# A change to a kernel

A Trainium2 kernel in Tile. Each change is traced through the code before it is run; then its result is given, and at the end why.

## The inputs

From the reference program:

~~~python
D_MODEL = 1024
BATCH = 1
SEQ = 2048
DEPTH = 1
HG_HEADS = 8
HG_DK = 128
HG_DV = D_MODEL // HG_HEADS
HG_CHUNK = 64
RET_HEADS = 8
RET_DV = D_MODEL // RET_HEADS
RET_DK = RET_DV // 2
RET_CHUNK = 128
ROPE_BASE = 10000.0
EPS = 1e-6
HG_Q = HG_HEADS * HG_DK
HG_V = HG_HEADS * HG_DV
RET_Q = RET_HEADS * RET_DK
RET_V = RET_HEADS * RET_DV
SPLITS = [HG_Q, HG_Q, HG_V, HG_V, RET_Q, RET_Q, RET_V, RET_V, D_MODEL, D_MODEL]
D_IN = sum(SPLITS)
kernel_name = "hybrid_hgrn2_retention_gated_block"
_drawn_inputs = setup_inputs
def setup_inputs(seed: int = 0) -> dict:
    key = jax.random.key(seed)
    ks = jax.random.split(key, 12)
    f32 = jnp.float32
    x = jax.random.normal(ks[0], (BATCH, SEQ, D_MODEL), f32)
    c = jax.random.normal(ks[1], (BATCH, D_MODEL), f32)
    norm_g = 1.0 + 0.05 * jax.random.normal(ks[2], (DEPTH, D_MODEL), f32)
    w_ada = 0.5 * D_MODEL ** -0.5 * jax.random.normal(ks[3], (DEPTH, D_MODEL, 3 * D_MODEL), f32)
    b_ada = 0.02 * jax.random.normal(ks[4], (DEPTH, 3 * D_MODEL), f32)
    w_in = D_MODEL ** -0.5 * jax.random.normal(ks[5], (DEPTH, D_MODEL, D_IN), f32)
    hg_lb_logits = 0.5 * jax.random.normal(ks[6], (DEPTH + 1, HG_Q), f32)
    hg_norm_g = 1.0 + 0.05 * jax.random.normal(ks[7], (DEPTH, HG_V), f32)
    ret_norm_g = 1.0 + 0.05 * jax.random.normal(ks[8], (DEPTH, RET_V), f32)
    w_out = D_MODEL ** -0.5 * jax.random.normal(ks[9], (DEPTH, D_MODEL, D_MODEL), f32)
    final_g = 1.0 + 0.05 * jax.random.normal(ks[10], (D_MODEL,), f32)
    return {"x": x, "c": c, "norm_g": norm_g, "w_ada": w_ada, "b_ada": b_ada,
            "w_in": w_in, "hg_lb_logits": hg_lb_logits, "hg_norm_g": hg_norm_g,
            "ret_norm_g": ret_norm_g, "w_out": w_out, "final_g": final_g}
def setup_inputs(seed=0):
    import zlib
    import numpy as np
    out = dict(_drawn_inputs(seed))
    spreads = {}
    factors = {'norm_g': 4.096, 'b_ada': 3.833, 'hg_lb_logits': 8.0, 'hg_norm_g': 8.0, 'ret_norm_g': 8.0}
    for name, (base, spread) in spreads.items():
        noise = np.random.default_rng([zlib.crc32(name.encode()), seed]).standard_normal(out[name].shape)
        drawn = base * np.exp(spread * noise) if base else spread * noise
        out[name] = __import__('jax').numpy.asarray(drawn.astype(out[name].dtype))
    for name, factor in factors.items():
        out[name] = (out[name] * factor).astype(out[name].dtype)
    return out
~~~

## The kernel

This version passes the check below. Parts that the changes do not touch are left out, as marked.

~~~python
from contextlib import ExitStack, contextmanager
from itertools import chain
import concourse.bass as bass
import concourse.tile as tile
from concourse import mybir
from concourse.masks import make_identity
from concourse._compat import with_exitstack
F32 = mybir.dt.float32
F32R = mybir.dt.float32r
I32 = mybir.dt.int32
U8 = mybir.dt.uint8
AF = mybir.ActivationFunctionType
ALU = mybir.AluOpType
AX = mybir.AxisListType
PSUM = bass.MemoryType.PSUM
DRAM = bass.MemoryType.DRAM
EPS = 1e-6
D = 1024
L = 2048
P = 128
KT = D // P
H = 8
NP = H // 2
SB = 1024
NSB = L // SB
BLK = 512
NBLK = SB // BLK
CH = SB // P
NA = 28
# ... lines 30 to 57 stand in the diff
    nc = tc.nc
    V, S, G = nc.vector, nc.scalar, nc.gpsimd
    class InOrder:
        def matmul(self, **kw):
            return tc.keep_in_program_order(nc.tensor.matmul(**kw))
        def transpose(self, **kw):
            return tc.keep_in_program_order(nc.tensor.transpose(**kw))
    PE = InOrder()
    cpool = ctx.enter_context(tc.tile_pool(name="cpool", bufs=1))
    apool = ctx.enter_context(tc.tile_pool(name="apool", bufs=1))
    wpool = ctx.enter_context(tc.tile_pool(name="wpool", bufs=1))
    upool = ctx.enter_context(tc.tile_pool(name="upool", bufs=1))
    dpool = ctx.enter_context(tc.tile_pool(name="dpool", bufs=1, space=DRAM))
    pp = ctx.enter_context(tc.tile_pool(name="pp", bufs=1, space=PSUM))
    small = {"o": 2, "lv": 1, "x0": 1, "x1": 1, "v": 1}
    def bank(name, tag):
        return pp.tile([P, 512], F32, name=name, tag=tag, bufs=small[tag])
    def tmp(name, cols=512):
        return upool.tile([P, cols], F32, name=name, tag="tp", bufs=NTP)
    def dram(name, shape):
        return dpool.tile(shape, F32, name=name, tag=name)
    def const(name, shape, src, dt=F32):
# ... lines 80 to 83 left out
    def const_(name, shape, src, dt=F32):
# ... lines 85 to 87 left out
    NC = 4 * NBLK
# ... lines 89 to 96 left out
        G.tensor_copy(out=dmsk, in_=m32[:, 64:66].unsqueeze(1).broadcast_to([P, NC, 2]))
        for t, src in lates:
            nc.sync.dma_start(out=t, in_=src)
        V.tensor_scalar(out=epsx, in0=epsx, scalar1=float(P), scalar2=None, op0=ALU.mult)
        V.tensor_scalar(out=gnt, in0=gnt, scalar1=float(P) ** 0.5, scalar2=None, op0=ALU.mult)
    ident = cpool.tile([P, P], F32, name="ident", tag="ident")
# ... lines 103 to 108 left out
    xrows = []
    xwhere = [("f", 1)] + [("k", 2)] * 2 + [("q", 2)] * 2 + [("A", NA)] * 3
    for t in range(8):
        tag, bufs = xwhere[t]
        n = {"f": 2 * 513, "k": 1025, "q": 1024, "A": 1024}[tag]
        pool = apool if tag == "A" else upool
        xrows.append(pool.tile([P, n], F32, name=f"xrow{t}", tag=tag, bufs=bufs)[:, 0:1024])
# ... lines 116 to 118 left out
        load_rows(t)
    ng = const("ng", [P, KT], a["ng_t"])
    bad = const("bad", [P, 2 * KT], a["bada_t"])
# ... lines 122 to 127 stand in the diff
    V.tensor_scalar(out=bad[:, KT : 2 * KT], in0=bad[:, KT : 2 * KT], scalar1=1.0, scalar2=None, op0=ALU.add)
    def lower_bounds():
        lbt = tmp("lbt", 4 * H)
        V.tensor_tensor(out=lbt[:, 0:H], in0=lg[:, 0:H], in1=lg[:, H : 2 * H], op=ALU.max)
        V.tensor_tensor(out=lbt[:, H : 2 * H], in0=lg[:, 0:H], in1=lbt[:, 0:H], op=ALU.subtract)
        V.tensor_tensor(out=lbt[:, 2 * H : 3 * H], in0=lg[:, H : 2 * H], in1=lbt[:, 0:H], op=ALU.subtract)
        S.activation(out=lbt[:, H : 3 * H], in_=lbt[:, H : 3 * H], func=AF.Exp)
        V.tensor_tensor(out=lbt[:, 3 * H : 4 * H], in0=lbt[:, H : 2 * H], in1=lbt[:, 2 * H : 3 * H], op=ALU.add)
# ... lines 136 to 141 stand in the diff
            G.tensor_scalar(out=ss, in0=ss, scalar1=n * EPS, scalar2=None, op0=ALU.add)
        else:
            G.tensor_tensor(out=ss, in0=ss, in1=eps, op=ALU.add)
        G.tensor_tensor(out=dst, in0=ss, in1=mhalf.broadcast_to([P, w]), op=ALU.pow)
    epsx = const_("epsx", [P, H], a["epsx"])
# ... lines 147 to 156 stand in the diff
            self.lanes = []
            self.side = []
            self.late = []
# ... lines 160 to 180 left out
        def post(self, wait, fn):
            self.posts.append((self.now + wait, fn))
        def deliver(self, all_=False):
            some = False
            for x in list(self.posts):
                if all_ or x[0] <= self.now:
                    self.posts.remove(x)
                    x[1]()
                    some = True
            return some
# ... lines 191 to 221 left out
    bg = Background()
    held = {}
    def take(tag, cap):
        n = 0
        while held.get(tag, 0) >= cap:
            bg.force()
            n += 1
            if n > 400:
                raise RuntimeError(f"no {tag} is freed")
        if n:
            print("forced", tag, n)
        held[tag] = held.get(tag, 0) + 1
    def give(tag, n=1):
        held[tag] -= n
    combos = {}
    CNAMES = ("A11", "A12", "A22", "S1", "S3", "S2", "S4")
    def halves(t):
        return t[:, 0, :], t[:, 1, :]
    def a_tile(name):
        return halves(apool.tile([P, 2, 512], F32R, name=name, tag="A", bufs=NA))
    def split_into(t, src):
# ... lines 243 to 251 stand in the diff
        use("S3", h21)
        V.tensor_tensor(out=h11, in0=h22, in1=h11, op=ALU.subtract)
        use("S2", h11)
        V.tensor_tensor(out=h12, in0=h12, in1=h11, op=ALU.add)
        use("S4", h12)
    def resident(sb, j):
        def use(nm, src):
# ... lines 259 to 264 stand in the diff
        made = []
        for i in range(2):
            w = apool.tile([P, 1024], F32, name=f"wa{kt}_{i}", tag="A", bufs=NA)
# ... lines 268 to 270 left out
    def row_of_c():
        scb = apool.tile([P, 1024], F32, name="scb", tag="A", bufs=NA)
# ... lines 273 to 284 left out
    def ada(kt, ws, scb):
        m = mods[:, 2 * kt : 2 * kt + 2]
        for i in range(2):
            w = ws[i]
            V.tensor_tensor_reduce(
                out=w, in0=w, in1=scb, scale=1.0, scalar=bad[:, i * KT + kt : i * KT + kt + 1], op0=ALU.mult, op1=ALU.add,
                accum_out=m[:, i : i + 1],
            )
        V.scalar_tensor_tensor(
            out=m[:, 1:2], in0=m[:, 1:2], scalar=float(D) ** 0.5, in1=ng[:, kt : kt + 1], op0=ALU.mult, op1=ALU.mult
        )
        modp[kt], amul[kt] = m[:, 0:1], m[:, 1:2]
    def wsrc(q, b):
        kind, n = QUADS[q][1:]
        k, side = 2 * (b // 2), b % 2
        src, col = {
            "a": (lambda: a["w_a"][n // 2], 2 * (n % 2) + side),
            "v": (lambda: a["w_c"][n // 2], n % 2 + 2 * side),
            "b": (lambda: a["w_b"][n], side),
            "A": (lambda: a["w_d"][n], 2 * side),
            "B": (lambda: a["w_d"][n], 1 + 2 * side),
        }[kind]
# ... lines 307 to 313 stand in the diff
            self.parts = {}
# ... lines 315 to 330 stand in the diff
                nc.scalar.dma_start(out=as_src(t), in_=wsrc(q, {11: 0, 12: 2}.get(b, b)))
                self.nload += 1
        def have(self, q, b):
            while (q, b) not in self.raw:
                if not self.free:
                    raise RuntimeError(f"no weight tile for {QUADS[q]} {b}")
                self.load(0)
            return self.raw[q, b]
        def drop(self, q, b):
            del self.raw[q, b]
            self.free += 1
        def add(self, out, x, y):
            V.tensor_tensor(out=out, in0=x, in1=y, op=ALU.add)
        def split(self, t):
# ... lines 345 to 360 stand in the diff
                    y = [z.rearrange("p (k two h d) -> p two k h d", k=4, h=2, two=2) for z in t]
                    for two in range(2):
                        split_into([z[:, two] for z in y], x[:, two])
# ... lines 364 to 378 stand in the diff
        def pump(self, upto):
            while self.nsplit < min(upto, len(seq)):
                m, q = seq[self.nsplit]
                self.split(halves(wpool.tile([P, 2, 512], F32R, name=f"b{m}_{q}", tag="bw", bufs=NBW)))
    PRIO = 400
    W = Weights()
    ACOMBO = {1: "A11", 2: "A12", 3: "S4", 4: "A22", 5: "S1", 6: "S2", 7: "S3"}
    xb, yb, vb = {}, {}, {}
    def product_step(ps, m, q, j, first, last):
        sb = QUADS[q][0]
        at = combos[sb, ACOMBO[m], j]
        bt = W.parts[m, q]
        at_j = j % 2 * 2 + j // 2
        ls = [z[:, at_j * P : (at_j + 1) * P] for z in bt]
        for n, (x, y) in enumerate(((0, 0), (0, 1), (1, 0))):
            PE.matmul(
                out=ps, lhsT=ls[x], rhs=at[y], start=first and n == 0, stop=last and n == 2,
                skip_group_check=True,
            )
# ... lines 398 to 400 left out
        t = upool.tile([P, 512], F32, name=nm, tag="cc", bufs=NCC)
        S.activation(out=t, in_=ps, func=AF.Copy)
# ... lines 403 to 429 left out
    def xtag(q):
        return f"x{q % 2}"
# ... lines 432 to 449 left out
    hdone, rdone, vsent, rsent, usent, gsent, hfin = {}, {}, {}, {}, {}, {}, {}
    us = {}
    vd = {(h, sb): dram(f"vd{h}_{sb}", [SB, P]) for h in range(H) for sb in range(NSB)}
# ... lines 453 to 464 stand in the diff
            take_a(sb, n, ch, tb, z)
        elif kind == "v":
            take_v(sb, n, ch, tb, z)
        elif kind == "b":
            take_b(sb, n, ch, tb, z)
        else:
            take_g(sb, n, "AB".index(kind), ch, tb, z)
    def take_a(sb, h, ch, tb, z):
# ... lines 473 to 480 left out
            fkq[h, sb] = (f, k, q)
        f, k, q = fkq[h, sb]
# ... lines 483 to 493 stand in the diff
        if (ch, tb) == (0, 1):
            bg.lanes.append(tree(h, sb, f, k, q))
            bg.lanes.append(hgrn_out(h, sb))
    def take_v(sb, h, s, tb, z):
        y = tmp(f"vt{s}_{h}_{sb}_{tb}")
        V.transpose(out=y, in_=z)
        dst = (vdr[h // 2, sb][h % 2] if s else vd[h, sb])[tb * BLK : (tb + 1) * BLK, :]
        def store():
            for i in range(4):
                nc.sync.dma_start(
                    out=dst[:, 32 * i : 32 * i + 32].rearrange("(b a) j -> a b j", a=32),
# ... lines 505 to 511 stand in the diff
    def tables():
        for i, nm in enumerate(("cos", "sin")):
            x, y = tmp(f"tab{i}"), tmp(f"tabt{i}")
# ... lines 515 to 526 left out
    def load_rot(q, tb):
        b = QUADS[q][0] * NBLK + tb
        ct, sn = tmp(f"ct{q}_{tb}"), tmp(f"sn{q}_{tb}")
        sl = slice(b * BLK, (b + 1) * BLK)
        nc.sync.dma_start(out=ct, in_=lin[0, :, sl].unsqueeze(0).broadcast_to([4, 32, BLK]))
        for two in range(2):
            nc.sync.dma_start(
                out=sn[64 * two : 64 * two + 64, :], in_=lin[1 + two, :, sl].unsqueeze(0).broadcast_to([2, 32, BLK])
            )
        rots[tb] = ct, sn
    def take_b(sb, p, s, tb, z):
        b = sb * NBLK + tb
        nm = f"{s}_{p}_{b}"
        ct, sn = rots[tb]
        sw = tmp(f"sw{nm}")
        r = tmp(f"ro{nm}") if (s, tb) == (0, 1) else z
        V.tensor_tensor(out=sw[64:128, :], in0=z[0:64, :], in1=sn[0:64, :], op=ALU.mult)
# ... lines 544 to 566 stand in the diff
        n = 0
        while usent.get((s, h, b), bg.now) > bg.now - 5.0:
            bg.force()
            n += 1
            if n > 400:
# ... lines 572 to 582 stand in the diff
        nm = f"{s}_{h}_{b}"
        if ch == 0:
            sg = tmp(f"sz{nm}")
# ... lines 586 to 593 left out
        else:
            S.activation(out=z, in_=z, func=AF.Sigmoid)
            if tb == 1:
                gpart[1] = z
# ... lines 598 to 606 stand in the diff
        else:
            m = half.pop((h, b))
            V.tensor_tensor(out=m, in0=m, in1=u, op=ALU.add)
# ... lines 610 to 616 stand in the diff
        NU = NBLK
        f0 = upool.tile([P, NU], F32, name=f"f0{nm}", tag="f0", bufs=2)
        V.tensor_copy(out=f0, in_=f[:, :, 0])
        kk = k[:, 0 : NU * 512]
# ... lines 621 to 623 left out
        V.tensor_tensor(out=qk0, in0=q16[:, :, 0], in1=k16[:, :, 0], op=ALU.mult)
# ... lines 625 to 629 left out
        for li in range(7):
# ... lines 631 to 698 left out
            if m == 8:
                for r0 in range(0, P, 32):
# ... lines 701 to 731 stand in the diff
        for i in range(n):
            S.activation(out=junk, in_=pos[i], func=AF.Square, accum_out=ss[:, i : i + 1])
# ... lines 734 to 746 stand in the diff
            nc.sync.dma_start(out=st, in_=std[h])
# ... lines 748 to 776 stand in the diff
                while True:
                    ahead(n)
                    if n in age and bg.now >= age[n] + 6.0:
# ... lines 780 to 782 left out
                po = bank(f"poh{h}_{gc}", "o")
                sl = slice(n * P, (n + 1) * P)
# ... lines 785 to 790 left out
                if gc == 0:
                    V.tensor_copy(out=st, in_=po[:, P : 2 * P])
                elif not last:
# ... lines 794 to 802 stand in the diff
                        hfin[h, sb] = True
                        hnext[0] = (h + 1) % H
# ... lines 805 to 809 left out
    hnext = [0]
    rnext = [(0, 0)]
    def retention(p, sb):
        h0 = 2 * p
        g0 = sb * CH
        while rnext[0] != (sb, p):
            yield True
        rs = upool.tile([P, P], F32, name=f"rs{p}_{sb}", tag="rs", bufs=1)
        if sb:
            nc.sync.dma_start(out=rs, in_=rstd_d[p])
        qks, kzs, vrs, scms, age, u = {}, {}, {}, {}, {}, {}
        rows = [slice(64 * j, 64 * j + 64) for j in range(2)]
        dT = upool.tile([P, 256], F32, name=f"dT{p}_{sb}", tag="dT", bufs=1)
        nc.sync.dma_start(out=dT, in_=a["dT"][:, h0 * P : (h0 + 2) * P])
        def fetch(n):
            g = g0 + n
            qks[n] = upool.tile([P, 2, P], F32, name=f"rqk{p}_{g}", tag="rqk", bufs=NQP)
            sl = slice(n * P, (n + 1) * P)
            nc.sync.dma_start(out=qks[n], in_=rd[p, sb][:, :, sl].rearrange("s p t -> p s t"))
# ... lines 829 to 838 stand in the diff
            while nf < CH and nf <= n + 1:
                b = sb * NBLK + nf // 4
# ... lines 841 to 843 left out
                fetch(nf)
                nf += 1
# ... lines 846 to 856 stand in the diff
            last = g == L // P - 1
# ... lines 858 to 863 stand in the diff
                vb_ = [vrs[m][:, j, :] for j in range(2)]
                po = bank(f"por{p}_{g}", "o")
                pos = [po[:, 0:P], pt[:, 1, P : 2 * P]]
# ... lines 867 to 871 left out
                if not last:
                    for j, r in enumerate(rows):
                        PE.matmul(out=x[r, :], lhsT=kzs[m][:, r], rhs=vb_[j], start=True, stop=True)
# ... lines 875 to 880 stand in the diff
                        out=rs, in0=rs, scalar=gC[:, p : p + 1], in1=x, op0=ALU.mult, op1=ALU.add
                    )
# ... lines 883 to 885 left out
                for j in range(2):
                    PE.matmul(
# ... lines 888 to 900 stand in the diff
                        nc.sync.dma_start(out=rstd_d[p], in_=rs)
            n += 1
# ... lines 903 to 905 left out
        for tb in range(NBLK):
            b = sb * NBLK + tb
            rb = upool.tile([P, 512], F32, name=f"rb{b}", tag="mu", bufs=4)
            for t in range(4):
                ss = upool.tile([P, 2], F32, name=f"xss{b}_{t}", tag="ss", bufs=4)
# ... lines 911 to 950 left out
    def change_h(sb):
        for nm in ("A12", "S1", "A11", "S4", "S2", "S3", "A22"):
            for j in range(4):
# ... lines 954 to 956 left out
                split_into(t, x)
                yield
# ... lines 959 to 973 stand in the diff
        def turned(tb, kt):
            ps = bank(f"xps{tb}_{kt}", ("lv", "v")[tb])
            for n in range(4):
# ... lines 977 to 1031 stand in the diff
        for kt in range(KT):
            w = tmp(f"wg{j}_{kt}")
            nc.sync.dma_start(out=w, in_=a["w_gate"][j, kt])
# ... lines 1035 to 1042 left out
        for _ in range(2):
            yield
        ps = bank(f"gps{j}", "lv")
        PE.matmul(out=ps, lhsT=ones, rhs=acc, start=True, stop=True)
# ... lines 1047 to 1054 stand in the diff
                nc.sync.dma_start(out=w, in_=a["w_o"][kt // 2, nh][:, kt % 2, :])
                t = wod[kt, nh] = a_tile(f"wo{kt}_{nh}")
                V.tensor_tensor(out=w, in0=w, in1=gate[nh], op=ALU.mult)
# ... lines 1058 to 1070 left out
    def out_half(t, nh):
        if nh == 0:
            xts[t] = apool.tile([P, 1024], F32, name=f"xo{t}", tag="A", bufs=NA)
            nc.sync.dma_start(out=xts[t], in_=a["x"][t * P : (t + 1) * P, :])
            sss[t] = upool.tile([P, 2], F32, name=f"oss{t}", tag="ss", bufs=4)
        xh = [xts[t][:, i * 512 : (i + 1) * 512] for i in range(2)]
        ss = sss[t]
        fg = pro["fg"]
        ps = bank(f"ops{t}_{nh}", ("x0", "x1", "v")[pro["n"] % 3])
        pro["n"] += 1
        for kt in range(KT):
# ... lines 1082 to 1088 left out
        V.tensor_tensor(out=xh[nh], in0=xh[nh], in1=ps, op=ALU.add)
# ... lines 1090 to 1099 left out
        V.tensor_tensor(out=r[:, 0:1], in0=ss[:, 1:2], in1=ss[:, 0:1], op=ALU.add)
        rstd_of(r[:, 0:1], r[:, 0:1], D)
        S.activation(out=xh[0], in_=xh[0], func=AF.Copy, scale=r[:, 0:1])
        V.scalar_tensor_tensor(
            out=xh[1], in0=xh[1], scalar=r[:, 0:1], in1=fg[:, 512:1024], op0=ALU.mult, op1=ALU.mult
        )
# ... lines 1106 to 1123 stand in the diff
            bg.side.append(chain(ada_row(0), ada_row(1)))
        if (m, q) == (1, mid):
            pro["h"] = change_h(1)
        if (m, q - mid) in NEXT:
            some(pro["h"], NEXT[m, q - mid])
        if q == NQ - 1:
# ... lines 1130 to 1133 left out
            if m == 4:
                pro["fg"] = apool.tile([P, 1024], F32, name="fg", tag="A", bufs=NA)
                nc.sync.dma_start(out=pro["fg"], in_=a["fg"].broadcast_to([P, 1024]))
                V.tensor_scalar(
                    out=pro["fg"], in0=pro["fg"], scalar1=float(D) ** 0.5, scalar2=None, op0=ALU.mult
# ... lines 1139 to 1148 stand in the diff
    nm = 1
    for t, nh in order:
        while nm < min(t + 3, L // P):
            if nm == CH:
                bg.drain()
# ... lines 1154 to 1156 left out
    bg.drain()
# ... lines 1158 to 1171 left out
    epsx = (EPS / xi**2).T
    zeta = (np.exp(lg[:, None] * (P - 1.0 - idx)) * 0.125).T
# ... lines 1174 to 1240 left out
~~~

## The check

Each version is built for the chip and then run in the instruction-level simulator with its race detector on. The run must end, and the outputs must be finite and agree with the reference within bounds. A version can fail by a data race, a semaphore race, a deadlock, NaN or inf, wrong values, a read of memory that it has not written, or a refusal by the build. The simulator fills memory that was never written with NaN and refuses most reads of bytes that still belong to an earlier tile. Tile gives a tile its slot at its first write; tiles of one tag take their slots in the order in which the code first writes them, while other ready work may be reordered; a deadlock over slots is found when the kernel is built.

## Change 1, to the kernel above

~~~diff
--- before.py
+++ after.py
@@ -30,28 +30,21 @@
 NBW = 3
 NR = 5
 NCC = 5
-NTP = 5
+NTP = 4
 NQP = 3
-NVH = 3
-GAP = 7.0
-FIRST = 3
+NVH = 2
+GAP = 8.0
+FIRST = 2
 ORDER = """a0 v0 b0 v1 a1 b1 v2 a2 A0 B0 v3 a3 A1 B1 v4 b2 a4 A2 B2 v5 a5 A3 B3 v6 b3 a6 A4 B4 v7 a7 A5 B5 B6 A6 B7 A7"""
 def all_quads():
     return [(sb, x[0], int(x[1])) for sb in range(NSB) for x in ORDER.split()]
 QUADS = all_quads()
 NQ = len(QUADS)
 def product_order():
-    made = [(5, 0), (3, 0)]
-    for i in range(NQ):
-        nxt = i + 1
-        if i + 1 < FIRST:
-            made += [(6, i), (5, nxt), (7, i), (3, nxt), (4, i)]
-        elif i < FIRST:
-            made += [(6, i), (2, nxt), (7, i), (5, nxt), (4, i)]
-        elif i + 1 < NQ:
-            made += [(1, i), (3, i), (6, i), (2, nxt), (7, i), (5, nxt), (4, i)]
-        else:
-            made += [(1, i), (3, i), (6, i), (7, i), (4, i)]
+    made = [(5, 1), (3, 1), (6, 1)]
+    for i in range(1, NQ):
+        n = i + 1
+        made += [(2, n), (7, i), (1, n), (5, n), (4, i), (3, n), (6, n)] if n < NQ else [(7, i), (4, i)]
     return made
 @with_exitstack
 def tile_hybrid(ctx: ExitStack, tc: tile.TileContext, a: dict, out: bass.AP):
@@ -122,6 +115,7 @@
     lg = const("lg", [P, 2 * H], a["lb_t"])
     lb = cpool.tile([P, H], F32, name="lb", tag="lb")
     omlb = cpool.tile([P, H], F32, name="omlb", tag="omlb")
+    nomlb = cpool.tile([P, H], F32, name="nomlb", tag="nomlb")
     sc = cpool.tile([P, KT], F32, name="sc", tag="sc")
     S.activation(out=sc, in_=cT, func=AF.Sigmoid)
     V.tensor_tensor(out=sc, in0=sc, in1=cT, op=ALU.mult)
@@ -136,6 +130,7 @@
         V.reciprocal(lbt[:, 3 * H : 4 * H], lbt[:, 3 * H : 4 * H])
         V.tensor_tensor(out=lb, in0=lbt[:, H : 2 * H], in1=lbt[:, 3 * H : 4 * H], op=ALU.mult)
         V.tensor_scalar(out=omlb, in0=lb, scalar1=-1.0, scalar2=1.0, op0=ALU.mult, op1=ALU.add)
+        V.tensor_scalar(out=nomlb, in0=lb, scalar1=1.0, scalar2=-1.0, op0=ALU.mult, op1=ALU.add)
     def rstd_of(dst, ss, n, eps=None):
         w = ss.shape[-1]
         if eps is None:
@@ -147,10 +142,9 @@
     gC = const_("gC", [P, NP], a["gC"])
     zeta = const_("zeta", [P, H], a["zeta"])
     gnt = const_("gnt", [P, 2 * H], a["gn"].rearrange("s n (j e) -> e (s n j)", j=2))
-    af = cpool.tile([P, NC, P], F32, name="af", tag="af")
-    G.memset(af, 0.0)
     ad = cpool.tile([P, NC, 32], F32, name="ad", tag="ad")
     G.memset(ad, 0.0)
+    junk = cpool.tile([P, P], mybir.dt.bfloat16, name="junk", tag="junk")
     mT_dram = [dram(f"mT{sb}_{b}", [H, P, BLK]) for sb in range(NSB) for b in range(NBLK)]
     class Background:
         def __init__(self):
@@ -243,9 +237,8 @@
         S.activation(out=t[0], in_=src, func=AF.Copy)
         return V.tensor_tensor(out=t[1], in0=src, in1=t[0], op=ALU.subtract)
     def combine(h11, h12, h21, h22, use):
-        use("A11", h11)
-        use("A12", h12)
-        use("A22", h22)
+        for nm, t in (("A11", h11), ("A12", h12), ("A22", h22)):
+            use(nm, t)
         V.tensor_tensor(out=h22, in0=h21, in1=h22, op=ALU.subtract)
         use("S1", h22)
         V.tensor_tensor(out=h21, in0=h11, in1=h21, op=ALU.subtract)
@@ -259,6 +252,9 @@
             t = combos[sb, nm, j] = a_tile(f"{nm}_{sb}_{j}")
             split_into(t, src)
         return use
+    def sums_of(sb, j):
+        use = resident(sb, j)
+        return lambda nm, src: use(nm, src) if nm[0] == "S" else None
     modp, amul = {}, {}
     mods = cpool.tile([P, 2 * KT], F32, name="mods", tag="mods")
     def ada_load(kt):
@@ -307,7 +303,7 @@
         return src()[k : k + 2, :, :, col * P : (col + 1) * P].rearrange("k p i c -> p i k c")
     def as_src(t):
         return t.rearrange("p (i k c) -> p i k c", k=2, i=2)
-    seq = [(m, q) for q in range(FIRST) for m in (1, 2)] + product_order()
+    seq = [(1, 1), (2, 1)] + product_order()
     class Weights:
         def __init__(self):
             self.raw = {}
@@ -315,16 +311,16 @@
             self.nload = 0
             self.nsplit = 0
             self.free = NR
-            self.order = [(q, m + 10) for q in range(FIRST) for m in (1, 2)]
+            self.order = [(1, 11), (1, 12)]
             for m, q in seq:
-                want = {2: (2,), 5: (0, 1), 3: (3,)}.get(m, ())
+                want = {2: (2,), 1: (0,), 5: (1,), 3: (3,)}.get(m, ())
                 if q < FIRST:
                     want = {5: (0, 1), 3: (3,), 6: (2,)}.get(m, ())
                 self.order += [(q, b) for b in want]
         def tile(self, nm):
             self.free -= 1
             return wpool.tile([P, 512], F32, name=nm, tag="r", bufs=NR)
-        def load(self, reserve=1):
+        def load(self, reserve=0):
             while self.nload < len(self.order) and self.free > reserve:
                 q, b = self.order[self.nload]
                 t = self.raw[q, b] = self.tile(f"w{q}_{b}")
@@ -345,16 +341,12 @@
             m, q = seq[self.nsplit]
             have = self.have
             with tc.high_priority(offset=PRIO):
+                first = q < FIRST
                 if m == 5:
-                    b11, b12 = have(q, 0), have(q, 1)
-                    if not self.free:
-                        raise RuntimeError("no tile for a sum of weights")
-                    z = self.raw[q, 5] = self.tile(f"wz{q}")
-                    self.add(z, b11, b12)
+                    self.add(have(q, 0), have(q, 0), have(q, 1))
                 elif m == 6:
-                    self.add(have(q, 5), have(q, 5), have(q, 3))
-                first = q < FIRST
-                b = {1: 11 if first else 0, 2: 12 if first else 2, 3: 3, 4: 2, 5: 5, 6: 5, 7: 1}[m]
+                    self.add(have(q, 0), have(q, 0), have(q, 3))
+                b = {1: 11 if first else 0, 2: 12 if first else 2, 3: 3, 4: 2, 5: 0, 6: 0, 7: 1}[m]
                 src = have(q, b)
                 if QUADS[q][1] == "b":
                     x = src.rearrange("p (k h two d) -> p two k h d", k=4, h=2, two=2)
@@ -364,15 +356,13 @@
                 else:
                     split_into(t, src)
                 if m == 6:
-                    self.add(have(q, 2), have(q, 2), have(q, 5))
+                    self.add(have(q, 2), have(q, 2), have(q, 0))
                     self.add(have(q, 1), have(q, 1), have(q, 3))
             if m == 6:
-                self.drop(q, 5)
+                self.drop(q, 0)
                 self.drop(q, 3)
-            if m in (1, 7, 4) or first and m == 2:
+            if m in (7, 4) or first and m < 3:
                 self.drop(q, b)
-            if m == 5 and first:
-                self.drop(q, 0)
             self.parts[m, q] = t
             self.nsplit += 1
             self.load()
@@ -453,12 +443,13 @@
     vdr = {(p, sb): dram(f"vdr{p}_{sb}", [2, SB, P]) for p in range(NP) for sb in range(NSB)}
     ud = {(s, h, b): dram(f"ud{s}_{h}_{b}", [P, 512]) for s in range(2) for h in range(H) for b in range(2 * NSB)}
     rd = {(p, sb): dram(f"rd{p}_{sb}", [2, P, SB]) for p in range(NP) for sb in range(NSB)}
-    kzd = {(p, sb): dram(f"kzd{p}_{sb}", [SB, P]) for p in range(NP) for sb in range(NSB)}
     std = [dram(f"std{h}", [P, P]) for h in range(H)]
     rstd_d = [dram(f"rsd{p}", [P, P]) for p in range(NP)]
     gated = dram("gated", [2, P, 512])
     fkq = {}
+    seq_q = [0]
     def deliver(q, ch, tb, z):
+        seq_q[0] = q
         sb, kind, n = QUADS[q]
         b = sb * NBLK + tb
         if kind == "a":
@@ -483,11 +474,12 @@
         sg = tmp(f"sg{h}_{sb}_{ch}_{tb}")
         S.activation(out=sg, in_=z, func=AF.Sigmoid)
         if ch == 0:
-            V.tensor_scalar(
-                out=f[:, tb, 0:512], in0=sg, scalar1=omlb[:, h : h + 1], scalar2=lb[:, h : h + 1], op0=ALU.mult, op1=ALU.add
+            S.activation(
+                out=f[:, tb, 0:512], in_=sg, func=AF.Identity, scale=omlb[:, h : h + 1], bias=lb[:, h : h + 1]
             )
-            V.tensor_scalar(
-                out=k[:, tb * 512 : (tb + 1) * 512], in0=f[:, tb, 0:512], scalar1=-1.0, scalar2=1.0, op0=ALU.mult, op1=ALU.add
+            S.activation(
+                out=k[:, tb * 512 : (tb + 1) * 512], in_=sg, func=AF.Identity, scale=nomlb[:, h : h + 1],
+                bias=omlb[:, h : h + 1],
             )
         else:
             V.tensor_tensor(out=q[:, tb * 512 : (tb + 1) * 512], in0=z, in1=sg, op=ALU.mult)
@@ -505,7 +497,7 @@
                     in_=y[32 * i : 32 * i + 32, :].rearrange("a (b j) -> a b j", j=32),
                 )
             vsent[s, h, sb * NBLK + tb] = bg.now
-        bg.post(3.0, store)
+        bg.post(5.0, store)
         if (s, tb) == (0, 1) and h % 2:
             bg.lanes.insert(0, retention(h // 2, sb))
     lin = dram("lin", [3, 32, L])
@@ -544,23 +536,13 @@
         V.tensor_tensor(out=sw[0:64, :], in0=z[64:128, :], in1=sn[64:128, :], op=ALU.mult)
         V.tensor_tensor(out=r, in0=z, in1=ct, op=ALU.mult)
         V.tensor_tensor(out=r, in0=r, in1=sw, op=ALU.add)
-        if s == 1:
-            V.transpose(out=sw, in_=r)
         def store():
             dst = rd[p, sb][s].rearrange("(h two d) t -> two h d t", two=2, d=32)[:, :, :, tb * BLK : (tb + 1) * BLK]
             for two in range(2):
                 nc.sync.dma_start(out=dst[two], in_=r[64 * two : 64 * two + 64, :])
-            if s == 1:
-                kz = kzd[p, sb][tb * BLK : (tb + 1) * BLK, :]
-                for i in range(4):
-                    c0 = (i % 2) * 64 + (i // 2) * 32
-                    nc.sync.dma_start(
-                        out=kz[:, c0 : c0 + 32].rearrange("(b a) j -> a b j", a=32),
-                        in_=sw[32 * i : 32 * i + 32, :].rearrange("a (b j) -> a b j", j=32),
-                    )
             rsent[s, p, b] = bg.now
-        bg.post(4.0, store)
-    gpart, mus, half = {}, {}, {}
+        bg.post(6.0, store)
+    gpart, mus, uts, half, waits = {}, {}, {}, {}, {}
     def fetch_u(q, tb):
         sb, kind, h = QUADS[q]
         s, b = "AB".index(kind), sb * NBLK + tb
@@ -572,11 +554,13 @@
                 raise RuntimeError(f"no u {s} {h} {b}")
         if n:
             print("forced u", s, h, b, n)
-        ut = mus[s, tb] = upool.tile([P, 512], F32, name=f"mu{s}_{h}_{b}", tag="mu", bufs=4)
-        for i in range(4):
-            nc.sync.dma_start(
-                out=ut[32 * i : 32 * i + 32, :].rearrange("e (c j t) -> e c j t", c=4, j=4),
-                in_=ud[s, h, b].rearrange("(j e) (c i t) -> i e c j t", j=4, c=4, i=4)[i],
+        ut = mus[h, s, tb] = upool.tile([P, 512], F32, name=f"mu{s}_{h}_{b}", tag="mu", bufs=4)
+        nc.sync.dma_start(out=ut, in_=ud[s, h, b])
+    def turned_u(h, s, tb, tag):
+        ps = uts[h, s, tb] = bank(f"uT{h}_{s}_{tb}", tag)
+        for c in range(4):
+            PE.transpose(
+                out=ps[:, c * P : (c + 1) * P], in_=mus[h, s, tb][:, c * P : (c + 1) * P], identity=ident
             )
     def take_g(sb, h, s, ch, tb, z):
         b = sb * NBLK + tb
@@ -598,9 +582,15 @@
                 return
             g = gpart.pop(0)
             V.tensor_tensor(out=g, in0=g, in1=z, op=ALU.mult)
-        u = mus.pop((s, tb))
+        if tb == 0:
+            meet(sb, h, s, tb, g)
+        else:
+            waits[0] = (xtag(seq_q[0]), h, s, tb, lambda: meet(sb, h, s, tb, g))
+    def meet(sb, h, s, tb, g):
+        b = sb * NBLK + tb
+        u = mus.pop((h, s, tb))
         V.scalar_tensor_tensor(
-            out=u, in0=g, scalar=gnt[:, s * H + h : s * H + h + 1], in1=u, op0=ALU.mult, op1=ALU.mult
+            out=u, in0=g, scalar=gnt[:, s * H + h : s * H + h + 1], in1=uts.pop((h, s, tb)), op0=ALU.mult, op1=ALU.mult
         )
         if (h, b) not in half:
             half[h, b] = u
@@ -610,7 +600,7 @@
             def store():
                 nc.sync.dma_start(out=mT_dram[b][h], in_=m)
                 msent[h, b] = bg.now
-            bg.post(3.0, store)
+            bg.post(8.0, store)
     msent = {}
     def tree(h, sb, f, k, q):
         nm = f"{h}_{sb}"
@@ -701,31 +691,17 @@
                     S.activation(out=af[r0 : r0 + 32, :, r0 : r0 + 32], in_=ad[r0 : r0 + 32], func=AF.Copy)
         tl = upool.tile([P, NC], F32, name=f"tl{nm}", tag="tl", bufs=2)
         V.tensor_copy(out=tl.rearrange("p (j c) -> p j c", j=NU), in_=f[:, :, 0:4])
-        ff = f.rearrange("p j t -> p (j t)")[:, 0 : NU * 512]
-        placed = kk.rearrange("p (c d) -> p c d", c=NC)
-        age = {}
+        give("f")
+        yield
         for bb in range(NBLK):
-            V.transpose(out=ff[:, bb * 512 : (bb + 1) * 512], in_=kk[:, bb * 512 : (bb + 1) * 512])
-            dk = dpool.tile([P, 512], F32, name=f"dk{nm}_{bb}", tag="dk", bufs=2 * NBLK)
-            def fetch(bb=bb, dk=dk):
-                for j in range(4):
-                    nc.sync.dma_start(
-                        out=placed[32 * j : 32 * j + 32, 4 * bb : 4 * bb + 4, :].rearrange("r c (i t) -> r c i t", i=4),
-                        in_=dk.rearrange("(i r) (c j t) -> j r c i t", i=4, c=4, j=4)[j],
-                    )
-                age[bb] = bg.now
-            def store(bb=bb, dk=dk, fetch=fetch):
-                nc.sync.dma_start(out=dk, in_=ff[:, bb * 512 : (bb + 1) * 512])
-                if bb == NBLK - 1:
-                    give("f")
-                bg.post(4.0, fetch)
-            bg.post(4.0 + 2.0 * bb, store)
-        for bb in range(NBLK):
-            while bb not in age or bg.now < age[bb] + 9.0:
-                yield True
-            us[h, sb * NBLK + bb] = (q, kk, tl, f0)
-            yield True
-    def normed(pos, dsts, nm, junk, eps=None):
+            yield
+            ps = bank(f"kT{nm}_{bb}", "lv")
+            ks = kk[:, bb * 512 : (bb + 1) * 512]
+            for c in range(4):
+                PE.transpose(out=ps[:, c * P : (c + 1) * P], in_=ks[:, c * P : (c + 1) * P], identity=ident)
+            S.activation(out=ks, in_=ps, func=AF.Copy)
+            us[h, sb * NBLK + bb] = (q, kk, tl, f0, bg.now)
+    def normed(pos, dsts, nm, eps=None):
         n = len(pos)
         ss = upool.tile([P, 2], F32, name=f"ss{nm}", tag="ss", bufs=4)
         rr = upool.tile([P, 2], F32, name=f"rr{nm}", tag="rr", bufs=4)
@@ -734,13 +710,12 @@
         rstd_of(rr[:, 0:n], ss[:, 0:n], P, eps)
         for i in range(n):
             S.activation(out=dsts[i], in_=pos[i], func=AF.Copy, scale=rr[:, i : i + 1])
-    def turn_u(s, h, b, u):
-        y = tmp(f"ut{s}_{h}_{b}")
-        V.transpose(out=y, in_=u.rearrange("p c e -> p (c e)"))
+    def send_u(s, h, b, c, u):
         def store():
-            nc.sync.dma_start(out=ud[s, h, b], in_=y)
-            usent[s, h, b] = bg.now
-        bg.post(3.0, store)
+            nc.sync.dma_start(out=ud[s, h, b][:, (c - 1) * P : (c + 1) * P], in_=u.rearrange("p c e -> p (c e)"))
+            if c == 3:
+                usent[s, h, b] = bg.now
+        bg.post(5.0, store)
     def hgrn_out(h, sb):
         st = upool.tile([P, P], F32, name=f"st{h}_{sb}", tag="st", bufs=2)
         if sb:
@@ -748,29 +723,34 @@
         vs, age = {}, {}
         def fetch(n):
             b = sb * NBLK + n // 4
-            vs[n] = upool.tile([P, P], F32, name=f"vh{h}_{sb}_{n}", tag="vh", bufs=NVH)
-            nc.sync.dma_start(out=vs[n], in_=vd[h, sb][n * P : (n + 1) * P, :])
-            age[n] = bg.now
+            t = upool.tile([P, 2, P], F32, name=f"vh{h}_{sb}_{n}", tag="vh", bufs=NVH)
+            nc.sync.dma_start(out=t, in_=vd[h, sb][n * P : (n + 2) * P, :].rearrange("(c t) e -> t c e", t=P))
+            for c in range(2):
+                vs[n + c] = t[:, c, :]
+                age[n + c] = bg.now
         nf = 0
         def ahead(n):
             nonlocal nf
-            while nf < CH and nf <= n + 1:
+            while nf < CH and nf <= n + 2:
                 t = vsent.get((0, h, sb * NBLK + nf // 4))
-                if t is None or t > bg.now - 5.0:
+                if t is None or t > bg.now - 6.0:
                     return
                 fetch(nf)
-                nf += 1
+                nf += 2
         for bb in range(NBLK):
             b = sb * NBLK + bb
-            while (h, b) not in us:
+            while (h, b) not in us or (bb == 0 and h != hnext[0]):
                 if bb == 0 and h == hnext[0]:
                     ahead(0)
                 yield True
-            q, ktok, tl, f0 = us[h, b]
+            q, ktok, tl, f0, made = us[h, b]
+            while bg.now < made + 5.0:
+                yield True
             if b:
                 V.tensor_scalar(out=st, in0=st, scalar1=f0[:, bb : bb + 1], scalar2=None, op0=ALU.mult)
-            u = upool.tile([P, 4, P], F32, name=f"uh{h}_{b}", tag="uh", bufs=1)
             for cc in range(4):
+                if cc % 2 == 0:
+                    u = upool.tile([P, 2, P], F32, name=f"uh{h}_{b}_{cc}", tag="uh", bufs=2)
                 n = 4 * bb + cc
                 gc = 4 * b + cc
                 last = gc == L // P - 1
@@ -794,9 +774,10 @@
                     V.scalar_tensor_tensor(
                         out=st, in0=st, scalar=tl[:, n : n + 1], in1=po[:, P : 2 * P], op0=ALU.mult, op1=ALU.add
                     )
-                normed([o], [u[:, cc, :]], f"h{h}_{gc}", po[:, 2 * P : 3 * P])
+                normed([o], [u[:, cc % 2, :]], f"h{h}_{gc}")
+                if cc % 2:
+                    send_u(0, h, b, cc, u)
                 if cc == 3:
-                    turn_u(0, h, b, u)
                     if bb == NBLK - 1:
                         give("q")
                         give("k")
@@ -829,10 +810,8 @@
             age[n] = bg.now
         def fetch_v(n):
             g = g0 + n
-            kzs[n] = upool.tile([P, P], F32, name=f"rkz{p}_{g}", tag="rkz", bufs=2)
             vrs[n] = upool.tile([P, 2, P], F32, name=f"vr{p}_{g}", tag="vr", bufs=2)
             sl = slice(n * P, (n + 1) * P)
-            nc.sync.dma_start(out=kzs[n], in_=kzd[p, sb][sl, :])
             nc.sync.dma_start(out=vrs[n], in_=vdr[p, sb][:, sl, :].rearrange("j t e -> t j e"))
         n = nf = 0
         while n <= CH:
@@ -846,11 +825,6 @@
             if n < CH and (n not in age or bg.now < age[n] + 6.0):
                 yield True
                 continue
-            if n:
-                for j, r in enumerate(rows):
-                    S.activation(
-                        out=kzs[n - 1][:, r], in_=kzs[n - 1][:, r], func=AF.Copy, scale=zeta[:, h0 + j : h0 + j + 1]
-                    )
             if n < CH:
                 fetch_v(n)
             m, g = n - 1, g0 + n - 1
@@ -858,6 +832,8 @@
             pt = pp.tile([P, 2, 512], F32, name=f"rt{p}_{g0 + n}", tag="rt", bufs=1)
             x = pt[:, 0, P : 2 * P]
             if n < CH:
+                kz = pt[:, 1, 2 * P : 3 * P]
+                PE.transpose(out=kz, in_=qks[n][:, 1, :], identity=ident)
                 for j, r in enumerate(rows):
                     PE.matmul(out=pt[:, j, 0:P], lhsT=qks[n][r, 1, :], rhs=qks[n][r, 0, :], start=True, stop=True)
             if n:
@@ -875,6 +851,9 @@
             if n < CH:
                 scms[n] = upool.tile([P, 2, P], F32, name=f"scm{p}_{g0 + n}", tag="scm", bufs=2)
                 V.tensor_tensor(out=scms[n], in0=pt[:, :, 0:P], in1=dT.rearrange("p (j t) -> p j t", j=2), op=ALU.mult)
+                kzs[n] = upool.tile([P, P], F32, name=f"rkz{p}_{g0 + n}", tag="rkz", bufs=2)
+                for j, r in enumerate(rows):
+                    S.activation(out=kzs[n][:, r], in_=kz[:, r], func=AF.Copy, scale=zeta[:, h0 + j : h0 + j + 1])
             if n:
                 if g and not last:
                     V.scalar_tensor_tensor(
@@ -888,13 +867,13 @@
                         out=pos[j], lhsT=scms[m][:, j], rhs=vb_[j], start=g == 0, stop=True, skip_group_check=True
                     )
                 b = g // 4
-                if m % 4 == 0:
+                if m % 2 == 0:
                     for j in range(2):
-                        u[j] = upool.tile([P, 4, P], F32, name=f"ur{h0 + j}_{b}", tag="ur", bufs=2)
-                normed(pos, [u[j][:, m % 4, :] for j in range(2)], f"r{p}_{g}", po[:, 2 * P : 3 * P], epsx[:, h0 : h0 + 2])
-                if m % 4 == 3:
+                        u[j] = upool.tile([P, 2, P], F32, name=f"ur{h0 + j}_{g}", tag="ur", bufs=4)
+                normed(pos, [u[j][:, m % 2, :] for j in range(2)], f"r{p}_{g}", epsx[:, h0 : h0 + 2])
+                if m % 2:
                     for j in range(2):
-                        turn_u(1, h0 + j, b, u[j])
+                        send_u(1, h0 + j, b, m % 4, u[j])
                 if m == CH - 1:
                     rnext[0] = (sb, p + 1) if p + 1 < NP else (sb + 1, 0)
                     if not last:
@@ -959,15 +938,14 @@
     def opening():
         was = {0: ada_load(0)}
         scb = row_of_c()
-        W.load()
         was[4] = ada_load(4)
         for t in range(4, 8):
             load_rows(t)
-        rs = {}
+        sqj = upool.tile([P, 1024], mybir.dt.bfloat16, name="sqj", tag="tp", bufs=NTP)
+        raws = {}
         def stats(t):
             ss = upool.tile([P, 2], F32, name=f"x0ss{t}", tag="ss", bufs=4)
-            sq = pp.tile([P, 2, 512], F32, name=f"x0sq{t}", tag="rt", bufs=1)
-            S.activation(out=sq.rearrange("p a b -> p (a b)"), in_=xrows[t], func=AF.Square, accum_out=ss[:, 0:1])
+            S.activation(out=sqj, in_=xrows[t], func=AF.Square, accum_out=ss[:, 0:1])
             r = upool.tile([P, 2], F32, name=f"x0r{t}", tag="rr", bufs=4)
             rstd_of(r[:, 0:1], ss[:, 0:1], D)
             S.activation(out=xrows[t], in_=xrows[t], func=AF.Copy, scale=r[:, 0:1])
@@ -977,55 +955,105 @@
                 PE.transpose(
                     out=ps[:, n * P : (n + 1) * P], in_=xrows[4 * tb + n][:, kt * P : (kt + 1) * P], identity=ident
                 )
-            x = tmp(f"h0_{tb}_{kt}")
+            if tb:
+                x = tmp(f"h0_{tb}_{kt}")
+            elif kt == 3:
+                x = upool.tile([P, 512], F32, name="h0_3", tag="cc", bufs=NCC)
+            elif kt == 7:
+                x = tmp("h0_7")
+            else:
+                if kt < 4:
+                    raws[kt] = apool.tile([P, 2, 512], F32, name=f"h0_{kt}", tag="A", bufs=NA)
+                x = raws[kt % 4][:, kt // 4, :]
             S.activation(out=x, in_=ps, func=AF.Identity, scale=amul[kt], bias=modp[kt])
             return x
+        def split_a(tb, kt, x):
+            if kt < 4 and tb:
+                t = [upool.tile([P, 512], F32R, name=f"A21_{kt}_{i}", tag="mu", bufs=4) for i in range(2)]
+                split_into(t, x)
+                return t
+            nm = "A22" if tb else ("A11", "A12")[kt // 4]
+            t = combos[0, nm, kt % 4] = a_tile(f"{nm}_0_{kt % 4}")
+            split_into(t, x)
+            return t
+        hs, ats = {}, {}
+        KO = [0, 4, 1, 5, 2, 6, 3, 7]
+        def prepare(tb, s):
+            kt = KO[s]
+            if tb == 0:
+                ada(kt, was.pop(kt), scb)
+            hs[tb, kt] = turned(tb, kt)
+            ats[tb, kt] = split_a(tb, kt, hs[tb, kt])
+        def plain_step(ps, b, at, kt):
+            j = kt % 4
+            at_j = j % 2 * 2 + j // 2
+            ls = [z[:, at_j * P : (at_j + 1) * P] for z in plain[b]]
+            for n, (x, y) in enumerate(((0, 0), (0, 1), (1, 0))):
+                PE.matmul(
+                    out=ps, lhsT=ls[x], rhs=at[y], start=kt == KO[0] and n == 0, stop=kt == KO[-1] and n == 2,
+                    skip_group_check=True,
+                )
+        def part_tile(nm, tag, bufs):
+            return [upool.tile([P, 512], F32R, name=f"{nm}_{x}", tag=tag, bufs=bufs) for x in range(2)]
         for t in range(4):
             stats(t)
-        hs = {}
-        KO = [0, 4, 1, 5, 2, 6, 3, 7]
-        for i in range(2 * FIRST):
-            m, q = seq[i]
-            if i < NBW:
-                t = halves(wpool.tile([P, 2, 512], F32R, name=f"b{m}_{q}", tag="bw", bufs=NBW))
+        plain = {}
+        def plain_split(b):
+            w = W.tile(f"wp{b}")
+            nc.scalar.dma_start(out=as_src(w), in_=wsrc(0, b))
+            if b < 3:
+                t = halves(wpool.tile([P, 2, 512], F32R, name=f"bp{b}", tag="bw", bufs=NBW))
             else:
-                tag, bufs = ("cc", NCC) if i < NBW + 2 else ("ur", 2)
-                t = [upool.tile([P, 512], F32R, name=f"b{m}_{q}_{x}", tag=tag, bufs=bufs) for x in range(2)]
-            W.split(t)
-        for s, kt in enumerate(KO):
+                t = part_tile("bp3", "cc", NCC)
+            split_into(t, w)
+            W.free += 1
+            plain[b] = t
+        for b in (0, 1):
+            plain_split(b)
+        prepare(0, 0)
+        for b in (2, 3):
+            plain_split(b)
+        W.load()
+        W.split(part_tile("b1_1", "cc", NCC))
+        W.split(halves(upool.tile([P, 2, 512], F32R, name="b2_1", tag="af", bufs=1)))
+        two = pp.tile([P, 2, 512], F32, name="c01_y1", tag="rt", bufs=1)
+        acc = {(0, 0): bank("c00", "o"), (1, 0): bank("c10", "o"), (1, 1): bank("c11", "x0"), (0, 1): two[:, 0, :]}
+        xb[1], yb[1] = bank("x1", "x1"), two[:, 1, :]
+        for s in range(KT + 2):
+            if s < 2:
+                for t in (4 + 2 * s, 5 + 2 * s):
+                    stats(t)
             if s + 2 < KT:
                 was[KO[s + 2]] = ada_load(KO[s + 2])
-            ada(kt, was.pop(kt), scb)
-            hs[0, kt] = turned(0, kt)
-            if s == 1:
-                for t in range(4, 8):
-                    stats(t)
-                hs[1, 0] = turned(1, 0)
-            if s:
-                hs[1, kt] = turned(1, kt)
-            if s % 2:
-                j = s // 2
-                combine(hs.pop((0, j)), hs.pop((0, 4 + j)), hs.pop((1, j)), hs.pop((1, 4 + j)), resident(0, j))
-                if s == 1:
-                    two = pp.tile([P, 2, 512], F32, name="xy2", tag="rt", bufs=1)
-                    xb[0], yb[0] = bank("x0", "x0"), bank("y0", "o")
-                    xb[1], yb[1] = bank("x1", "x1"), bank("y1", "o")
-                    xb[2], yb[2] = two[:, 0, :], two[:, 1, :]
-                for q in range(FIRST):
-                    product_step(xb[q], 1, q, j, j == 0, j == 3)
-                    product_step(yb[q], 2, q, j, j == 0, j == 3)
-        for q in range(FIRST):
-            W.parts.pop((1, q))
-            W.parts.pop((2, q))
+            if s + 1 < KT:
+                prepare(0, s + 1)
+            if 0 <= s - 1 < KT:
+                prepare(1, s - 1)
+            if s < KT:
+                kt = KO[s]
+                for ch in range(2):
+                    plain_step(acc[ch, 0], 2 * (kt // 4) + ch, ats[0, kt], kt)
+                m, j = 1 + kt // 4, kt % 4
+                product_step(yb[1] if m == 2 else xb[1], m, 1, j, j == 0, j == 3)
+            if s >= 2:
+                kt = KO[s - 2]
+                for ch in range(2):
+                    plain_step(acc[ch, 1], 2 * (kt // 4) + ch, ats[1, kt], kt)
+                if kt >= 4:
+                    j = kt - 4
+                    combine(hs.pop((0, j)), hs.pop((0, 4 + j)), hs.pop((1, j)), hs.pop((1, 4 + j)), sums_of(0, j))
+        for m in (1, 2):
+            W.parts.pop((m, 1))
+        after(2, 1)
         lower_bounds()
+        for ch, tb in ((0, 0), (1, 0), (1, 1), (0, 1)):
+            deliver(0, ch, tb, acc[ch, tb])
+        after(1, 1)
         late_consts()
         tables()
-        load_rot(2, 0)
-        for q in range(FIRST):
-            after(2, q)
-            if q == 0:
-                after(1, q)
     opening()
+    af = upool.tile([P, NC, P], F32, name="af", tag="af", bufs=1)
+    G.memset(af, 0.0)
     gate, wod, mts, xts, sss, pro = {}, {}, {}, {}, {}, {}
     def ada_row(j):
         acc = upool.tile([P, 512], F32, name=f"acc{j}", tag="mu", bufs=4)
@@ -1047,8 +1075,10 @@
         V.tensor_tensor(out=acc, in0=ps, in1=bgt, op=ALU.add)
         nc.sync.dma_start(out=gated[j], in_=acc)
     def load_wo():
+        take("f", 1)
+        both = upool.tile([P, 1024], F32, name="gates", tag="f", bufs=1)
         for nh in range(2):
-            gate[nh] = upool.tile([P, 512], F32, name=f"gate{nh}", tag="mu", bufs=4)
+            gate[nh] = both[:, nh * 512 : (nh + 1) * 512]
             nc.sync.dma_start(out=gate[nh], in_=gated[nh])
             for kt in range(KT):
                 w = tmp(f"wr{kt}_{nh}")
@@ -1106,18 +1136,28 @@
         for i in range(2):
             nc.sync.dma_start(out=out[t * P : (t + 1) * P, i * 512 : (i + 1) * 512], in_=xh[i])
         del mts[t], xts[t]
+    def meet_last():
+        tag, h, s, tb, fn = waits.pop(0)
+        turned_u(h, s, tb, tag)
+        fn()
     def some(gen, n):
         for _ in range(n):
             next(gen, None)
     NEXT = {(1, 0): 4, (3, 0): 4, (6, 0): 4, (2, 1): 4, (7, 0): 4, (4, 0): 4, (1, 1): 4}
     mid = max(i for i, q in enumerate(QUADS) if q[0] == 0)
-    for i in range(2 * FIRST, len(seq)):
+    for i in range(2, len(seq)):
         m, q = seq[i]
         kind = QUADS[q][1]
+        if m == 6 and 0 in waits:
+            meet_last()
+        if kind in "AB" and m == 6:
+            turned_u(QUADS[q][2], "AB".index(kind), 0, "v")
         if kind in "AB" and m in (2, 1):
             fetch_u(q, 2 - m)
-        if kind == "b" and m in (1, 6) and q >= FIRST:
-            load_rot(q, m // 6)
+        if kind == "b" and m == 2:
+            load_rot(q, 0)
+        if m == 2 and QUADS[q - 1][1] == "b":
+            load_rot(q - 1, 1)
         if QUADS[q] == (0, "a", 5) and m == 1:
             bg.side.append(next_h(1))
         if QUADS[q] == (1, "a", 5) and m == 1:
@@ -1139,10 +1179,7 @@
                 )
                 out_m(0)
         product(i)
-        if q < FIRST and m == 5 and q:
-            after(1, q)
-        if (m, q) == (6, 2):
-            load_rot(2, 1)
+    meet_last()
     pro["n"] = 0
     T0 = 2
     order = [(t, nh) for nh in range(2) for t in range(T0)] + [(t, nh) for t in range(T0, L // P) for nh in range(2)]
~~~

### Trace

**Step 1, the diff in order.**
- Constants: NTP 5→4, NVH 3→2, GAP, FIRST 3→2. `product_order` is rewritten.
- `nomlb` added. `af` leaves cpool and takes upool tag "af" after `opening()`. `junk` (bf16) added.
- `sums_of` skips the A names. `seq`, `self.order`, `load` and `split` change: the sum of weights goes in place into raw 0.
- `kzd` dropped. `f` and `k` now come from ScalarE. Store delays are longer.
- `fetch_u` loads untransposed. `turned_u`, `meet` and `waits` added.
- The tree transposes k on TensorE (bank "lv"). `send_u` stores two chunks at a time.
- hgrn fetches v in pairs. Retention transposes k in "rt".
- `opening` computes quad 0 plainly, with tiles in A, tp, cc, mu, bw, af and every PSUM tag.
- Gates move to tag "f". The main loop starts at 2, with moved `load_rot` and `meet_last`.

**Step 2, weights.** `seq` is (1,1),(2,1),(5,1),(3,1),(6,1),(2,2),(7,1),(1,2),(5,2),(4,1),(3,2),(6,2)... Is raw 0 still intact when m=1 reads it? For q>=2, (1,q) precedes (5,q), where `self.add(have(q, 0), have(q, 0), have(q, 1))` overwrites it. For q=1, m=1 reads raw 11 instead. At m=6, raw 0 becomes b0+b1+b3, then raw 2 and raw 1 are updated, and 0 and 3 are dropped. m=7 drops 1, and m=4 drops 2. That is the old arithmetic without tile 5.

Slots: `W.load()` takes (1,11),(1,12),(1,0),(1,1),(1,3). The two splits drop 11 and 12, bringing (1,2) and (2,2). (6,1) frees two, for (2,0) and (2,1). (7,1) frees one, for (2,3). Five always suffice, and each `have` finds its tile.

**Step 3, opening, A slots.** Start: w0 x2, scb, w4 x2, xrow5-7 = 8. Each `ada` frees two.
- End of s=5: A11 4, A12 3, A22 2, sums 8, xrows 3, scb, w7 x2, raws up to 2 = 25.
- s=7: A11+A12 8, A22 3, sums 12, xrows 3, raws[2] = 27.
- s=8: A22_3 replaces raws[2].
- s=9: the xrows have been released and the last four sums bring 28 of 28.

No wait here is for a later reader.

**Step 4, opening, small tags.** tp (4): `sqj` is last used by stats(7) at s=1. At s=3, hs(1,0), (1,4) and (1,1) are live. At s=7, h0_7, (1,2), (1,6) and (1,3) make four, and combine frees two. cc (5): bp3 two, b1_1 two, h0_3 one, exactly five. mu: A21 takes two, the next pair two steps later takes two. Tag "af": b2_1 is finished before `af` is first written, and `G.memset(af, 0.0)` writes all of it.

**Step 5, opening, PSUM.** o holds c00 and c10, x0 c11, x1 x1, rt c01 and y1, lv and v the transposes. That is eight banks, one accumulation group in each of the six that accumulate, so no `start` clears the bits of a group that still accumulates. The PSUM page of the Trainium skill makes that clearing bank-wide. The starts fall at kt=0 for plain steps and j=0 for product steps.

Values: b = 2*(kt//4)+ch picks B11/B12 for kt<4 and B21/B22 after. KO puts kt before kt+4, so raws[kt%4] exists. `combine` changes hs in place only after `split_a` read it, and `sums_of` drops the A names.

**Step 6, gates of HGRN.** `nomlb` = lb-1 and k = sg*(lb-1)+(1-lb) = (1-lb)(1-sg) = 1-f. `lower_bounds()` writes all three before the first `deliver`. Per-partition scale and bias are legal for ScalarE.

**Step 7, tree and us.** Each 128-column block of kk is transposed to tokens x features at the same offset, which is what `placed` held. The activation back into ks follows four reads of it. The tuple of five is unpacked as five. `give("f")` now stands after `tl` has read f, and no printed line reads f later.

**Step 8, u path.** ud now holds [token, c*128+e]. c=1 writes columns 0:256, c=3 writes 256:512. `usent` is set with the second. `turned_u` gives [e, token] per chunk. `meet` reads one PSUM operand on VectorE and writes SBUF: legal. Chunks n and n+1 of v: n=0 fetches pairs 0 and 2, n=2 fetches 4 into the slot of pair 0, finished at n=1.

**Step 9, retention.** Old column order c0=(i%2)*64+(i//2)*32 is head-major. rd is "(h two d)", so the transpose gives the same columns. The transpose into bank 1 comes before that round's matmuls with start=True in the same bank, and PE keeps program order, so no open partial sum is cleared. kz ends at column 384, clear of pos[1] at 128:256. kzs[n] is written before round n+1 reads it, with bufs=2.

**Step 10, mu and rot.** Does B5 B6 A6 need a fifth mu tile? At (2,B6) four are held: A5's two halves and B5's two. B5's tb 0 tile is freed by its `meet`, which needs the transposes issued at (6,B5) and the gate `g`, made from B5's products up to (6,B5). B6 tb 1 can take the tile freed at `meet_last`, issued ahead of the transposes that need it. Later ones come from stores, which need no later PE work. This is a delay, not a ring. Rot tables: the products show tb 0 complete by m=6 (from P1 and P2, then from P1, P6, P5 and P3), so at (2,q+1) ct/sn of tb 0 are dead. By `after(4, q)` the rot step's own tiles are ct, sn, sw, r = 4 of 4, without counting the background's.

**Step 11, NEXT.** (1,mid+1) now comes before (4,mid), so S3 is made at (1,1) and A22 at (4,0), ahead of product (4,mid) in the code. A22_1 must wait for A22_0, released by (4,mid). That product needs weights already split and PE order. The printed lines show no dependence of it on A22_1. Each other new group precedes its use.

**Step 12, junk and space.** `junk` is bf16, but `accum_out` is fp32, and ScalarE works in fp32. Space falls by 2 KiB in tp and grows by under 1 KiB elsewhere. Gates: 1024 of the 1026 floats of tag f.

**Step 13, PSUM of the late transposes.** `turned_u(..., "v")` before product 6 requires that "v" not be held for after(6). The lines that decide it are left out. `meet_last` uses x{q%2} after (4,q) has finished.

**Step 14, weighing.** No traced value or slot fails. The riskiest new access is the u transpose in "v"/"x" banks together with the full tp and A tags. What closes it in print is `turned_u(h, s, tb, tag)` standing after quad q's last product. Remaining doubt is a slot cycle in "v" or tp. Forecast: it will pass.

Verdict before the run: it passes the check (chance of passing: 69 in 100).

### Result

The version passed the check. It also gave the right result on a Trainium2 chip.

## Why change 1 passed

A near version deadlocked:

~~~text
DeadlockException: Deadlock detected!
Tile gate0_20082 (needed by I-20083, InstDMACopy from kernel.py::1080) is waiting for a slot of tag 'mu' of pool 'upool' (bufs=4); all of that tag's slots are held by mu0_7_2_20041, mu0_7_3_20080, mu1_7_2_19884, mu1_7_3_19923.
Tile sz0_7_2_20125 (needed by I-20126, InstActivation from kernel.py::570) is waiting for a slot of tag 'tp' of pool 'upool' (bufs=4); all of that tag's slots are held by wr0_0_20084, wr1_0_20090, wr2_0_20096, wr3_0_20102.
Tile uT7_1_1_20209 (needed by I-20210, InstMatmult from kernel.py::57) is waiting for a slot of tag 'x0' of pool 'pp' (bufs=1); all of that tag's slots are held by x70_19925.
[cut]
~~~

From that version to this one:

~~~diff
--- before.py
+++ after.py
@@ -1076,6 +1076,8 @@
         nc.sync.dma_start(out=gated[j], in_=acc)
     def load_wo():
+        take("f", 1)
+        both = upool.tile([P, 1024], F32, name="gates", tag="f", bufs=1)
         for nh in range(2):
-            gate[nh] = upool.tile([P, 512], F32, name=f"gate{nh}", tag="mu", bufs=4)
+            gate[nh] = both[:, nh * 512 : (nh + 1) * 512]
             nc.sync.dma_start(out=gate[nh], in_=gated[nh])
             for kt in range(KT):
~~~

The tightest place is the tail, where `load_wo` starts during quad A7. Tag "mu" has four slots. B7's first tile stays in `half` until A7's `meet` adds to it, B7's second still waits for its own `meet` (its transpose `uT7_1_1` is not done), and A7's own two already have their slots: the message lists exactly `mu1_7_2`, `mu1_7_3`, `mu0_7_2`, `mu0_7_3`.

In the near version `gate0` was a fifth "mu" tile. The multiply `in1=gate[nh]` kept `wr0_0` to `wr3_0` waiting in all four "tp" slots. `sz0_7_2`, which A7's gate needs before `meet` can free "mu", then found no "tp" slot. That closes the ring. `uT7_1_1` waiting on `x70` is likely a consequence.

Here `both = upool.tile([P, 1024], F32, name="gates", tag="f", bufs=1)` needs no "mu" slot. `take("f", 1)` forces background work until the last tree has called `give("f")`, and the tile fits: 1024 of 1026 floats. With the gates loaded, the `wr` tiles drain and "tp" turns over.

The rule, that a tile gets its slot at first write and tag order follows code order, is the checker's stated rule; the message fits it. The before kernel also put the gates in "mu", but met each `u` at once in `take_g`, under another product order and NTP 5. Which of these protected it was not run.

The trace in hindsight. The forecast was right. The counts of steps 2, 3, 4, 5 and 12 recompute as stated: 25, 27 and 28 tiles in tag A, eight banks, and "Gates: 1024 of the 1026 floats of tag f". That last line checked only the fit. Step 10 followed "mu" at B6 and did not follow A7, B7 and the gates, where the near version deadlocked, so the riskiest place named in step 14 was another one. Step 13 rested on left-out lines about bank "v", and step 14 left a slot cycle in "v" or tp open; the passing build settles both for this version.

To carry over. When a change delays the last use of a tile in a small tag, count that tag at the kernel's tail, including tiles parked for a partner and tiles that the next phase requests before the last quad is finished.
